# A change to a kernel

A Trainium2 kernel in raw Bass. Each change is traced through the code before it is run; then its result is given, and at the end why.

## The inputs

From the reference program:

~~~python
D_MODEL = 1024
BATCH = 1
SEQ = 128
DEPTH = 2
DEC_BATCH = 1
DEC_SEQ = 512
PAST_LEN = 128
GRID_W = 64
N_MIXERS = 2
N_DA = (DEPTH + 1) // 2
N_ML = DEPTH // 2
DA_HEADS = 8
DA_DK = 64
DA_DV = 2 * DA_DK
DA_QK = DA_HEADS * 2 * DA_DK
DA_V = DA_HEADS * DA_DV
ML_HEADS = 4
ML_DK = D_MODEL // 2 // ML_HEADS
ML_DV = D_MODEL // ML_HEADS
ML_QK = ML_HEADS * ML_DK
ML_V = ML_HEADS * ML_DV
ML_GATES = 2 * 2 * ML_HEADS
ML_IN = 2 * ML_QK + 2 * ML_V + ML_GATES
ML_CHUNK = 64
CONV_W = 3
D_FF = 2816
Q_BLOCK = 128
ROPE_THETA = 10000.0
ALPHA = (2 * DEPTH) ** 0.25
BETA = (8 * DEPTH) ** -0.25
EPS = 1e-5
kernel_name = 'hybrid_diffattn_mlstm_dit_step'
~~~

The reference program's inputs, by name, type and shape:

~~~text
x_prompt: float32 [1, 128, 1024]
x_sample: float32 [1, 512, 1024]
c: float32 [1, 1024]
cache_k: float32 [1, 1, 128, 8, 2, 64]
cache_v: float32 [1, 1, 128, 8, 128]
state_C: float32 [1, 1, 2, 4, 128, 256]
state_n: float32 [1, 1, 2, 4, 128]
state_m: float32 [1, 1, 2, 4]
c_ctx: float32 [1024]
ada_w: float32 [2, 1024, 6144]
ada_b: float32 [2, 6144]
ln_g: float32 [2, 2, 1024]
ln_b: float32 [2, 2, 1024]
da_w_qkv: float32 [1, 1024, 3072]
da_lam: float32 [1, 4, 64]
da_subln: float32 [1, 128]
da_w_o: float32 [1, 1024, 1024]
ml_w_in: float32 [1, 1024, 3088]
ml_conv_w: float32 [1, 3, 1024]
ml_conv_b: float32 [1, 1024]
ml_b_gate: float32 [1, 16]
ml_norm_w: float32 [1, 4, 256]
ml_w_out: float32 [1, 1024, 1024]
ffn_w_up: float32 [2, 1024, 5632]
ffn_conv_w: float32 [2, 3, 5632]
ffn_conv_b: float32 [2, 5632]
ffn_w_down: float32 [2, 2816, 1024]
~~~

## The kernel

This version passes the check below. Parts that the changes do not touch are left out, as marked.

~~~python
import math
from contextlib import ExitStack
import numpy as np
import concourse.bass as bass
from concourse import mybir
F32 = mybir.dt.float32
F32R = mybir.dt.float32r
ALU = mybir.AluOpType
ACT = mybir.ActivationFunctionType
AX = mybir.AxisListType
P = 128
D = 1024
KT = D // P
CTX, LAT = 128, 512
PAST = 128
C0, L0 = 0, CTX
TP = CTX + LAT
HALF = TP // 2
DFF = 2816
GH = DFF // P // 2
WMAX = GH * P
DA_HEADS, DK = 8, 64
ML_HEADS, MDK, MDV = 4, 128, 256
# ... lines 24 to 28 left out
QSCALE = DK ** -0.5
KSCALE = MDK ** -0.5
# ... lines 31 to 39 left out
PAD = 30
# ... lines 41 to 48 left out
V_MNW = V_SUB + 1
V_N0 = V_MNW + KT
V_M0 = V_N0 + 2 * ML_HEADS
V_BG = V_M0 + 2 * ML_HEADS
V_LAM = V_BG + 16
V_COND = V_LAM + 4 * DK
NV = V_COND + 2 * KT
# ... lines 56 to 65 left out
CUT = 6
# ... lines 67 to 76 left out
def _turn_uses():
    order = []
    for h in range(DA_HEADS):
# ... lines 80 to 86 left out
        if h:
            order.append(("r", h - 1))
    order += [("t", 5 * DA_HEADS - 1), ("r", DA_HEADS - 1)]
# ... lines 90 to 95 stand in the diff
    if what == "k":
# ... lines 97 to 100 left out
GR = 36
G_MAX, G_E0, G_MIN, G_WS = 0, 5, 10, 15
ABS_ROWS, A_ROWS, MAX_ROWS = 1, 2, 3
def _ml_uses():
    order = [("a", 0), ("a", 1), ("g", 0)]
    for h in range(ML_HEADS):
        if h:
            order.append(("t", 5 * h - 1))
        order += [("k", h), ("t", 5 * h)]
        if h:
            order.append(("c", h - 1))
        order.append(("t", 5 * h + 1))
        if h:
            order.append(("s", h - 1))
        order += [("n", h), ("t", 5 * h + 2), ("t", 5 * h + 3)]
    order += [("t", 5 * ML_HEADS - 1), ("c", ML_HEADS - 1), ("s", ML_HEADS - 1)]
    return {u: n for n, u in enumerate(order)}
MUSE = _ml_uses()
def _ml_unit(what, h):
# ... lines 120 to 128 left out
def hybrid_step(nc, a, o):
    ctx = ExitStack()
    with ctx:
        def sb(name, shape, dt=F32, scope=ctx):
            return scope.enter_context(nc.sbuf_tensor(name, shape, dt))
        def ps(name, shape, scope=ctx):
            return scope.enter_context(nc.psum_tensor(name, shape, F32))
        def sem(name):
            return ctx.enter_context(nc.semaphore(name))
        X = sb("X", [P, KT, TP])
# ... lines 139 to 143 left out
        vec = sb("vec", [P, NV])
        ident = sb("ident", [P, P])
        ones = sb("ones", [P, P])
        mean_w = sb("mean_w", [P, P])
        cond = sb("cond", [P, KT, 2])
# ... lines 149 to 161 left out
        h32 = [h32t[:, k, :] for k in range(2)]
# ... lines 163 to 186 left out
        with ExitStack() as s:
            O32 = sb("O32", [P, KT, TP], F32, s)
            v32 = sb("v32", [P, TP], F32, s)
            KW = TP + PAST
            KW = TP + PAST
# ... lines 192 to 213 left out
            lam = sb("lam", [P, 8], F32, s)
            lamp = sb("lamp", [P, 2, DK], F32, s)
        with ExitStack() as s:
# ... lines 217 to 242 stand in the diff
            mdn = sb("mdn", [P, 12], F32, s)
            Ar = sb("Ar", [P, TP], F32, s)
            hO = sb("hO", [P, 2, TP], F32, s)
            sig = sb("sig", [P, 2, TP], F32, s)
# ... lines 247 to 253 stand in the diff
            def decay(d, c0, c1):
                return spread[:, d, d * P + c0:d * P + c1]
# ... lines 256 to 276 left out
        with ExitStack() as s:
            mS = ps("mS", [P, 2, 512], s)
            mT = ps("mT", [P, 2, 512], s)
# ... lines 280 to 295 left out
        fw_used, frow_copied, frow_turned = sem("fw_used"), sem("frow_copied"), sem("frow_turned")
        mods_ready = sem("mods_ready")
        lw_landed = [sem(f"lw_landed{k}") for k in range(5)]
        lw_used, lrow_copied, lrow_turned, lmods_ready = (
            sem(n) for n in ("lw_used", "lrow_copied", "lrow_turned", "lmods_ready"))
        mur_ready, side_ready = sem("mur_ready"), sem("side_ready")
# ... lines 302 to 308 stand in the diff
            sem(n) for n in ("mu_done", "musq_ready", "sq_ready", "ss_ready", "va_done", "var_ready", "rstd_ready",
                             "rstd_psum", "xn_ready"))
        half_done, half_added, sx_half, ss_half, hh_hi, hh_lo = (
            sem(n) for n in ("half_done", "half_added", "sx_half", "ss_half", "hh_hi", "hh_lo"))
# ... lines 313 to 319 stand in the diff
        roped, qk_hi, qk_ready, v_hi = (sem(n) for n in ("roped", "qk_hi", "qk_ready", "v_hi"))
        kv_out = [sem("k_out"), sem("v_out")]
        ck_split, sc_part = sem("ck_split"), sem("sc_part")
# ... lines 323 to 335 stand in the diff
            return slice(c * HALF, (c + 1) * HALF)
# ... lines 337 to 481 left out
        def _(pool):
# ... lines 483 to 508 left out
            def out_split(base, n, width, first):
                for i in range(first, KT):
                    k = i % 2
                    c0 = CUT * P if i == first == 2 else 0
# ... lines 513 to 615 left out
        def _(pe):
            mm = nc.tensor.matmul
# ... lines 618 to 744 left out
            def ffn(layer, base, n):
                for half in range(2):
# ... lines 747 to 787 left out
                    else:
# ... lines 789 to 795 stand in the diff
            kept = condp[:, :, :].rearrange("p a b -> p (a b)")
            for _ in range(WARM):
                mm(pspare[:, 0, 0:KT * (PAD + 32)], ones[:, :], kept, start=True, stop=True)
            def qkv(v, ks):
                tile(v // 2, v % 2, ks)
            def scores(h, st):
# ... lines 802 to 806 left out
                if i == 4:
                    pe.wait_ge(qk_ready, 2 * h + 2)
                    spans = [(0, C0, C0 + CTX, 0), (640, C0, C0 + CTX, 1)]
                    q0 = C0
                else:
                    spans = [(512, L0 + 512, KW, 0), (0, L0, L0 + 512, 0), (1024, L0 + 384, KW, 1), (640, L0, L0 + 384, 1)]
# ... lines 813 to 997 left out
            flatT = mT[:, :, :].rearrange("p a b -> p (a b)")
            flatO = mO[:, :, :].rearrange("p a b -> p (a b)")
            def m_wait(use):
                if MUSE[use] > 0:
                    pe.wait_ge(mt_free, MUSE[use])
# ... lines 1003 to 1018 left out
            def gate_tables():
# ... lines 1020 to 1026 left out
                nc.tensor.transpose(flatT[:, 64 * G_WS:64 * G_WS + GR], gr[1][:, C0:C0 + CTX], ident[0:GR, 0:GR]).then_inc(mt_full, 1)
            def m_scores(h, st):
                i = QT[st]
                if st == 0:
                    pe.wait_ge(mk_ready, h + 1)
# ... lines 1032 to 1038 stand in the diff
                last.then_inc(ms_done, 1)
# ... lines 1040 to 1046 stand in the diff
                pe.wait_ge(pj_copied, MCOP + _ml_unit(f"v{w}", h) + 1)
                if w:
                    pe.wait_ge(mv_lo, 2 * h + 1)
                elif h > 0:
                    pe.wait_ge(mo_free, 3 * h)
                v = (h32 if h else hOt)[w]
                for c in range(5):
                    col = L0 + c * P if c < 4 else C0
# ... lines 1055 to 1068 stand in the diff
                    dv = slice(w * P, (w + 1) * P)
# ... lines 1070 to 1077 stand in the diff
                                      stop=(c == len(terms) - 1 and n == 2))
                last.then_inc(mo_full, 1)
            def m_states(h):
                pe.wait_ge(mt_free, MUSE["k", h] + 1)
                m_wait(("n", h))
# ... lines 1083 to 1099 left out
            def m_head(h):
# ... lines 1101 to 1146 left out
                early(1, range(0, 3))
# ... lines 1148 to 1153 stand in the diff
                    m_scores(h, 3)
# ... lines 1155 to 1171 left out
                else:
# ... lines 1173 to 1179 left out
                    m_turn(h, 3)
# ... lines 1181 to 1187 stand in the diff
                    last.then_inc(g_done, 1)
# ... lines 1189 to 1196 left out
        def _(act):
            fn = nc.scalar.activation
# ... lines 1199 to 1303 left out
            def ffn(layer, base):
                for half in range(2):
# ... lines 1306 to 1350 left out
                        acc_tiles(b, 2 * layer + 1, WMAX)
# ... lines 1352 to 1358 stand in the diff
                    last = fn(Hh[:, j, t0:t1], X[:, j, t0:t1], ACT.Identity, scale=la[:, j, m:m + 1], bias=lb[:, j, m:m + 1])
# ... lines 1360 to 1370 left out
            def exps(h, st):
# ... lines 1372 to 1374 left out
                for m in range(2):
                    last = fn(pr[idx % 2][:, m, 0:w], psS[:, 640 * m:640 * m + w], ACT.Exp, bias=sm[:, 2 + m:3 + m],
                              scale=QSCALE, accum_out=sm[:, 4 + m:5 + m])
# ... lines 1378 to 1464 left out
            def last_head(h):
# ... lines 1466 to 1483 left out
                turned(h, 3)
# ... lines 1485 to 1492 stand in the diff
            act.wait_ge(w_hi, 3)
# ... lines 1494 to 1507 left out
            acc_tiles(U_WO, 0, D, parted=True)
# ... lines 1509 to 1518 stand in the diff
            evac(U_MLIN // 2, 0, sx[:, :])
            act.wait_ge(g_done, 1)
            fn(gr[0], mT[0:GR, :, 0:HALF], ACT.Identity, bias=gbias[0:GR, :])
            fn(gr[1], mT[64:64 + GR, :, 0:HALF], ACT.Identity, bias=gbias[64:64 + GR, :]).then_inc(g_copied, 1)
            flat = mT[:, :, :].rearrange("p a b -> p (a b)")
# ... lines 1524 to 1530 left out
            def m_exps(h, st):
                n, i = 5 * h + st, QT[st]
                if n > 0:
                    act.wait_ge(ma_ready, n)
                if st == 0:
                    act.wait_ge(gq_ready, 1)
                    if h:
                        act.wait_ge(masked, 2 * h)
                    else:
# ... lines 1540 to 1550 stand in the diff
                act.wait_ge(mt_full, MUSE["a", 2 * h + d] + 1)
                nc.scalar.copy(decay(d, 0, 3 * P), flat[:, d * P:d * P + 3 * P]).then_inc(ab_ready, 1)
# ... lines 1553 to 1559 left out
            def m_rows_out():
                act.wait_ge(gate_steps, A_ROWS)
                for d in range(2):
                    act.dma_start(decay_rows[ML_HEADS * d:ML_HEADS * (d + 1), :], Ar[32 * d:32 * d + ML_HEADS, :]).then_inc(spread_in, 16)
            def m_turned(h, st):
                i = QT[st]
                act.wait_ge(mt_full, MUSE["t", 5 * h + st] + 1)
                if i == 4:
# ... lines 1568 to 1574 stand in the diff
                    act.wait_ge(mout_done, h)
                at, w = (C0, P) if part == 0 else (L0 + (part - 1) * 2 * P, 2 * P)
                nc.scalar.copy(hO[:, :, at:at + w], mO[:, :, 0:w]).then_inc(mo_free, 1)
            def m_silu(h, w):
                act.wait_ge(mconv, 2 * h + w + 1)
                fn(h32[w][:, :], h32[w][:, :], ACT.Silu).then_inc(msilu, 1)
            def m_q_hi(h):
                if h > 0:
                    act.wait_ge(ms_done, 5 * h)
                act.wait_ge(msilu, 2 * h + 1)
                nc.scalar.copy(mQh[:, :], h32[0][:, :]).then_inc(mq_hi, 1)
            def m_k_hi(h):
# ... lines 1587 to 1593 stand in the diff
                nc.scalar.copy(vc[:, w * P:(w + 1) * P], t[:, 4, :])
                nc.scalar.copy(mVh[:, :, w * P:(w + 1) * P], t).then_inc(mv_hi, 1)
            def m_load_c(h):
# ... lines 1597 to 1606 stand in the diff
                for d in range(2):
                    act.dma_start(o["state_C"][4 * d + h], cst[:, d, :]).then_inc(c_out, 16)
            def m_squares(h):
                act.wait_ge(mt_free, MUSE["c", h] + 1)
                fn(ss[:, :], hO[:, 0, :], ACT.Square)
                fn(rs[:, :, :].rearrange("p a b -> p (a b)"), hO[:, 1, :], ACT.Square).then_inc(msq_ready, 1)
# ... lines 1613 to 1626 left out
            def m_head(h):
                prev, last = h > 0, h + 1 == ML_HEADS
                def early(w):
                    if last:
                        mevac(f"o{w}", h, h32[w][:, :])
                    else:
                        act.wait_ge(mconv, 2 * h + 2 + w)
# ... lines 1634 to 1644 stand in the diff
                    m_turned(h, 0)
# ... lines 1646 to 1652 left out
                    m_rstd(h - 1)
# ... lines 1654 to 1659 stand in the diff
                    m_c_hi(h)
                    m_exps(h, 2)
                    early(0)
# ... lines 1663 to 1668 stand in the diff
                    early(1)
                    output_hi(O32m, mout_done, range(0, 4), per=2)
# ... lines 1671 to 1680 left out
                else:
# ... lines 1682 to 1691 left out
                        mevac("o0", h, sig[:, 0, :])
# ... lines 1693 to 1705 stand in the diff
            act.wait_ge(mconv, 1)
            evac(U_MLIN // 2, 1, sx[:, :], pairs=2)
            act.wait_ge(gate_steps, ABS_ROWS)
            fn(gr[2], gr[2], ACT.Exp, scale=-1.0)
            act.drain()
            fn(gr[2], gr[2], ACT.Ln, bias=1.0).then_inc(ln_ready, 1)
# ... lines 1712 to 1720 left out
            gate_exps()
# ... lines 1722 to 1727 stand in the diff
                act.wait_ge(mlast_done, w + 1)
                nc.scalar.copy(Hh[:, KT - 2 + w, :], O32m[:, KT - 2 + w, :]).then_inc(h_hi, 1)
            act.wait_ge(c_out, 32 * ML_HEADS)
# ... lines 1731 to 1735 left out
        def _(dve):
            tt, ts, stt = nc.vector.tensor_tensor, nc.vector.tensor_scalar, nc.vector.scalar_tensor_tensor
# ... lines 1738 to 1765 left out
            def copy_last():
                dve.wait_ge(lw_used, 4 * (NB - NP))
                nc.vector.tensor_copy(v32[:, L0:L0 + LAT], lrow).then_inc(lrow_copied, 1)
            def copy_block(half):
                dve.wait_ge(fw_used, 4 * RUN * (half + 1))
                nc.vector.tensor_copy(frow[:, :], pfrow[:, :]).then_inc(frow_copied, 1)
# ... lines 1772 to 1779 stand in the diff
                for m in range(2):
                    ts(la[:, :, m], b_scale, 1.0, None, ALU.add)
# ... lines 1782 to 1843 left out
            def layer_norm(n, base, gate, third=None):
# ... lines 1845 to 1879 left out
                def scale(j, i):
# ... lines 1881 to 2015 left out
# ... lines 2016 to 2024 stand in the diff
                dve.wait_ge(sc_done, 5 * h + st + 1)
                w = CTX if st == 0 else LAT + PAST
# ... lines 2027 to 2029 left out
                ts(sm[:, 2:4], sm[:, 0:2], -QSCALE, None, ALU.mult).then_inc(nmax_ready, 1)
# ... lines 2031 to 2156 left out
            def gate_columns():
# ... lines 2158 to 2161 left out
                for r, c in GCOL:
                    stt(out=gtmp[r:r + 4, :], in0=vec[r:r + 4, V_BG + c:V_BG + c + 4], scalar=1.0, in1=ident[r:r + 4, r:r + 4],
                        op0=ALU.mult, op1=ALU.mult, accum_out=gbias[r:r + 4, :])
                dve.drain()
# ... lines 2166 to 2182 stand in the diff
            dve.wait_ge(tri_in, 16)
            ts(mKh[:, TP:TP + P], ident[:, :], 1.0, None, ALU.mult)
            ts(mKl[:, TP:TP + P], ident[:, :], 0.0, None, ALU.mult)
            flat = mT[:, :, :].rearrange("p a b -> p (a b)")
            scan = nc.vector.tensor_tensor_scan
            lat, ctx_ = slice(L0, L0 + LAT), slice(C0, C0 + CTX)
            lat_rev, ctx_rev = slice(L0 + LAT - 1, L0 - 1, -1), slice(C0 + CTX - 1, None, -1)
            back = slice(32, GR)
            def gate_rows():
# ... lines 2192 to 2203 left out
                for span, rev in ((lat, lat_rev), (ctx_, ctx_rev)):
                    scan(O32m[back, 2, rev], ones[back, 0:1].to_broadcast([4, span.stop - span.start]), O32m[back, 0, rev], 0.0,
                         ALU.mult, ALU.add)
                dve.drain()
# ... lines 2208 to 2220 stand in the diff
                    last = tt(mst[r, :], O32m[r, 3, c:c + 1], O32m[r, 2, c:c + 1], ALU.add)
                last.then_inc(gate_steps, 1)
                dve.drain()
            def gate_tables():
                dve.wait_ge(mt_full, MUSE["g", 0] + 1)
# ... lines 2226 to 2230 left out
            def m_mask(h, d):
# ... lines 2232 to 2234 left out
                else:
                    dve.wait_ge(ab_ready, d + 1)
                t = (spread[:, d, :] if h else flat[:, 0:5 * P]).rearrange("p (i k) -> p i k", i=5)
                tt(am[:, d, :].rearrange("p (i k) -> p i k", i=5), t, trm[:, d, None, :].to_broadcast([P, 5, P]),
                   ALU.add).then_inc(masked if h else mt_free, 1)
            def m_combine(h, st):
# ... lines 2241 to 2254 stand in the diff
                    dve.drain()
                stt(out=mdn[:, 4:6], in0=mdn[:, 0:2], scalar=-1.0, in1=mdn[:, 0:2], op0=ALU.mult, op1=ALU.max)
# ... lines 2257 to 2261 left out
                if n > 0:
                    p = MUSE["t", n - 1]
                    dve.wait_ge(mt_full, p + 1)
                if i < 4:
# ... lines 2266 to 2275 stand in the diff
                    op1=ALU.add).then_inc(ma_ready, 1)
            def m_turned(h, st):
                i = QT[st]
                dve.wait_ge(mat_hi, 5 * h + st + 1)
                if i == 4:
# ... lines 2281 to 2287 stand in the diff
                if h > 1:
                    dve.wait_ge(mv_full, 2 * (h - 1) + w + 1)
                elif h == 1 and w == 1:
                    dve.wait_ge(mt_full, MUSE["k", 0] + 1)
                c = h32[w]
                tap = [col(V_MCW + KT * t + 4 * w + h) for t in range(3)]
                conv(c, sx, tap, col(V_MCB + 4 * w + h)).then_inc(mconv, 1)
            def m_q_lo(h):
                dve.wait_ge(mq_hi, 2 * h + 1)
                tt(mQl[:, :], h32[0][:, :], mQh[:, :].bitcast(F32), ALU.subtract)
# ... lines 2298 to 2304 stand in the diff
                t = mO[:, :, :].rearrange("p a b -> p (a b)")[:, 0:5 * P].rearrange("p (c q) -> p c q", c=5)
# ... lines 2306 to 2317 stand in the diff
                    x = hO[:, w, :].rearrange("p (a b) -> p a b", a=2)
                    last = stt(out=x, in0=mT[:, :, 0:HALF], scalar=-1.0 / MDV, in1=x, op0=ALU.mult, op1=ALU.add)
                last.then_inc(mt_free, 1)
            def last_centre(h):
                dve.wait_ge(mt_full, MUSE["c", h] + 1)
# ... lines 2323 to 2336 left out
            def m_final(h):
# ... lines 2338 to 2345 left out
                last.then_inc(mout_done, 1)
            def m_head(h):
                prev, last = h > 0, h + 1 == ML_HEADS
# ... lines 2349 to 2354 stand in the diff
                    m_c_lo(h)
# ... lines 2356 to 2358 left out
                    m_centre(h - 1)
# ... lines 2360 to 2365 stand in the diff
                    m_v_lo(h, 1)
                    m_turned(h, 0)
                    m_combine(h, 1)
                    m_c_lo(h)
                m_turned(h, 1)
# ... lines 2371 to 2378 stand in the diff
                    m_conv(h + 1, 1)
# ... lines 2380 to 2388 left out
            m_mask(0, 0)
# ... lines 2390 to 2395 stand in the diff
            last_centre(ML_HEADS - 1)
# ... lines 2397 to 2428 left out
def _layout(x):
# ... lines 2430 to 2434 left out
    order = [[t for j in range(h * GH, (h + 1) * GH) for t in (j, 2 * GH + j)] for h in range(2)]
# ... lines 2436 to 2438 left out
    vec = [cols(x["ada_b"])] + [cols(x["ln_g"]), cols(x["ln_b"])]
# ... lines 2440 to 2482 left out
~~~

## The check

Each version is built for the chip and then run in the instruction-level simulator with its race detector on. The run must end, and the outputs must be finite and agree with the reference within bounds. A version can fail by a data race, a semaphore race, a deadlock, NaN or inf, wrong values, a read of memory that it has not written, or a refusal by the build. The simulator fills memory that was never written with NaN and refuses most reads of bytes that still belong to an earlier tile.

## Change 1, to the kernel above

~~~diff
--- before.py
+++ after.py
@@ -90,6 +90,8 @@
     return {u: n for n, u in enumerate(order)}
 USE = _turn_uses()
 QT = (4, 0, 1, 2, 3)
+HL = LAT // 2
+NC = TP + P
 def _qkv_unit(what, h):
     if what == "q":
         return 3 * h - 1 if h else 0
@@ -217,26 +219,32 @@
             O32m = sb("O32m", [P, KT, TP], F32, s)
             mQh = sb("mQh", [P, TP], F32R, s)
             mQl = sb("mQl", [P, TP], F32R, s)
-            mKh = sb("mKh", [P, TP + P + 2], F32R, s)
-            mKl = sb("mKl", [P, TP + P + 2], F32R, s)
+            mKh = sb("mKh", [P, NC + 4], F32R, s)
+            mKl = sb("mKl", [P, NC + 4], F32R, s)
             mVh = sb("mVh", [P, 5, MDV], F32R, s)
             mVl = sb("mVl", [P, 5, MDV], F32R, s)
-            mCh = sb("mCh", [P, 2, MDV], F32R, s)
-            mCl = sb("mCl", [P, 2, MDV], F32R, s)
-            mAh = sb("mAh", [P, 6, 2 * P], F32R, s)
-            mAl = sb("mAl", [P, 6, 2 * P], F32R, s)
+            mCh = sb("mCh", [P, 4, MDV], F32R, s)
+            mCl = sb("mCl", [P, 4, MDV], F32R, s)
+            mAh = sb("mAh", [P, 4, 2 * P], F32R, s)
+            mAl = sb("mAl", [P, 4, 2 * P], F32R, s)
             mAph = sb("mAph", [P, P], F32R, s)
             mApl = sb("mApl", [P, P], F32R, s)
             with ExitStack() as g:
                 wgf = sb("wgf", [P, KT, 16], F32, g)
                 wgh = sb("wgh", [P, KT, GROWS], F32R, g)
                 wgl = sb("wgl", [P, KT, GROWS], F32R, g)
-            mW = sb("mW", [P, 2, LAT], F32, s)
-            mA = sb("mA", [P, 6 * P], F32, s)
+            mW = sb("mW", [P, 2, HL], F32, s)
+            mA = sb("mA", [P, 4 * P], F32, s)
+            with ExitStack() as g:
+                kws = sb("kws", [P, 2, HL], F32, g)
+                cst = sb("cst", [P, 2, MDV], F32, g)
+            kTh = sb("kTh", [P, 4, P], F32R, s)
+            kTl = sb("kTl", [P, 4, P], F32R, s)
             vc = sb("vc", [P, MDV + 2], F32, s)
             kw = sb("kw", [P, 2, P], F32, s)
             c0 = sb("c0", [P, 2, MDV], F32, s)
-            cst = c0
+            mref = sb("mref", [P, 8], F32, s)
+            nsum = sb("nsum", [P, 4], F32, s)
             spread = sb("spread", [P, 2, 5 * P], F32, s)
             am = sb("am", [P, 2, 5 * P], F32, s)
             gq = sb("gq", [P, 16, 2, ML_HEADS], F32, s)
@@ -247,7 +255,7 @@
             trm = sb("trm", [P, 2, P], F32, s)
             gnb = sb("gnb", [P, 1], F32, s)
             gbias = sb("gbias", [P, 1], F32, s)
-            gm0 = sb("gm0", [P, 1], F32, s)
+            gm0 = sb("gm0", [P, 3], F32, s)
             gtmp = sb("gtmp", [P, 4], F32, s)
             hOt = [hO[:, k, :] for k in range(2)]
             gr = [O32m[0:GR, k, :] for k in range(6)]
@@ -302,7 +310,7 @@
         coef_ready, x_scaled = sem("coef_ready"), sem("x_scaled")
         aw_used = sem("aw_used")
         row_copied, row_turned = sem("row_copied"), sem("row_turned")
-        cond_ready, cond_padded, ones_ready = sem("cond_ready"), sem("cond_padded"), sem("ones_ready")
+        cond_steps, ones_ready = sem("cond_steps"), sem("ones_ready")
         h_hi, h_ready = sem("h_hi"), sem("h_ready")
         o_ready, x_ready = sem("o_ready"), sem("x_ready")
         mu_done, musq_ready, sq_ready, ss_ready, va_done, var_ready, rstd_ready, rstd_psum, xn_ready = (
@@ -313,7 +321,7 @@
         conv_ready, silu_ready, prod_ready, g_hi, g_ready = (
             sem(n) for n in ("conv_ready", "silu_ready", "prod_ready", "g_hi", "g_ready"))
         out_done, y_ready = sem("out_done"), sem("y_ready")
-        lam_prod, lam_exp = sem("lam_prod"), sem("lam_exp")
+        lam_steps = sem("lam_steps")
         sc_done, nmax_ready, exp_ready, att_ready = (sem(n) for n in ("sc_done", "nmax_ready", "exp_ready", "att_ready"))
         t_full, t_free = sem("t_full"), sem("t_free")
         at_hi = sem("at_hi")
@@ -323,13 +331,13 @@
         ckc_hi = sem("ckc_hi")
         o_full, o_free, osq_ready, onorm, rms_ready = (
             sem(n) for n in ("o_full", "o_free", "osq_ready", "onorm", "rms_ready"))
-        (wg_in, wg_clear, tri_in, wgh_ready, wg_ready, g_done, g_copied, gate_steps, ln_ready, gx_ready,
+        (wg_in, wg_steps, tri_in, g_done, g_copied, gate_steps, ln_ready, gx_ready,
          gq_ready, ab_ready, mt_full, mt_free, ms_done, ma_ready, mk_ready, me_ready, mat_hi, mo_full, mo_free,
-         msq_ready, mrstd, mconv, msilu, mq_hi, mc_hi, c0_in, c0_split, mv_full, mv_hi, mv_lo, c_out, mout_done, sig_ready) = (
+         msq_ready, mrstd, mconv, msilu, mq_hi, mc_hi, c0_in, state_steps, state_casts, state_keys, state_sums, mv_full, mv_hi, mv_lo, c_out, mout_done, sig_ready) = (
             sem(n) for n in (
-                "wg_in", "wg_clear", "tri_in", "wgh_ready", "wg_ready", "g_done", "g_copied", "gate_steps", "ln_ready", "gx_ready", "gq_ready", "ab_ready", "mt_full", "mt_free", "ms_done", "ma_ready", "mk_ready",
+                "wg_in", "wg_steps", "tri_in", "g_done", "g_copied", "gate_steps", "ln_ready", "gx_ready", "gq_ready", "ab_ready", "mt_full", "mt_free", "ms_done", "ma_ready", "mk_ready",
                 "me_ready", "mat_hi", "mo_full", "mo_free", "msq_ready", "mrstd", "mconv", "msilu", "mq_hi",
-                "mc_hi", "c0_in", "c0_split", "mv_full", "mv_hi", "mv_lo", "c_out", "mout_done", "sig_ready"))
+                "mc_hi", "c0_in", "state_steps", "state_casts", "state_keys", "state_sums", "mv_full", "mv_hi", "mv_lo", "c_out", "mout_done", "sig_ready"))
         decay_rows = nc.dram_tensor("decay_rows", [2 * ML_HEADS, TP], F32).ap()
         block = ctx.enter_context(nc.Block())
         def cols_of(c):
@@ -789,7 +797,7 @@
                         with pe.Fori(1, KT // 2) as i:
                             down(i)
             pe.wait_ge(ones_ready, 1)
-            pe.wait_ge(cond_padded, 1)
+            pe.wait_ge(cond_steps, 2)
             ada_block(0)
             ada_block(1)
             ada_turn(0)
@@ -1032,7 +1040,10 @@
                 if h + st > 0:
                     pe.wait_ge(ma_ready, 5 * h + st)
                 q0 = C0 if i == 4 else L0 + i * P
-                spans = [(C0, C0 + CTX)] if i == 4 else [(L0, L0 + LAT), (L0 + LAT, L0 + LAT + P + 2)]
+                if st == 1:
+                    pe.wait_ge(state_keys, 3 * h + 2)
+                k_first = L0 + HL * (i // 2)
+                spans = [(C0, C0 + CTX)] if i == 4 else [(k_first, k_first + HL), (TP, NC + 4)]
                 for bank, (k0, k1) in enumerate(spans):
                     for n, (q, kk) in enumerate(((mQh, mKh), (mQh, mKl), (mQl, mKh))):
                         last = mm(mS[:, bank, 0:k1 - k0], q[:, q0:q0 + P], kk[:, k0:k1], start=(n == 0), stop=(n == 2))
@@ -1040,7 +1051,7 @@
             def m_turn(h, st):
                 pe.wait_ge(ma_ready, 5 * h + st + 1)
                 m_wait(("t", 5 * h + st))
-                for c in range(1 if st == 0 else 6):
+                for c in range(1 if st == 0 else 4):
                     last = nc.tensor.transpose(flatT[:, c * P:(c + 1) * P], mA[:, c * P:(c + 1) * P], ident[:, :])
                 last.then_inc(mt_full, 1)
             def m_turn_v(h, w):
@@ -1055,14 +1066,26 @@
                     last = nc.tensor.transpose(flatO[:, c * P:(c + 1) * P], v[:, col:col + P], ident[:, :])
                 last.then_inc(mv_full, 1)
             def m_turn_k(h):
+                pe.wait_ge(state_keys, 3 * h + 1)
                 m_wait(("k", h))
-                nc.tensor.transpose(flatT[:, 0:P], h32[1][:, C0:C0 + CTX], ident[:, :]).then_inc(mt_full, 1)
+                for c in range(4):
+                    nc.tensor.transpose(flatT[:, c * P:(c + 1) * P], kws[:, c // 2, (c % 2) * P:(c % 2 + 1) * P], ident[:, :])
+                nc.tensor.transpose(flatT[:, 4 * P:5 * P], h32[1][:, C0:C0 + CTX], ident[:, :]).then_inc(mt_full, 1)
+            def m_update(h):
+                pe.wait_ge(mt_free, MUSE["k", h] + 1)
+                pe.wait_ge(mv_lo, 2 * h + 2)
+                for d in range(2):
+                    for n, (k_, v_) in enumerate((k_, v_) for c in (2 * d, 2 * d + 1)
+                                                 for k_, v_ in ((kTh[:, c, :], mVh[:, c, :]), (kTh[:, c, :], mVl[:, c, :]),
+                                                                (kTl[:, c, :], mVh[:, c, :]))):
+                        last = mm(mS[:, d, HL:2 * HL], k_, v_, start=(n == 0), stop=(n == 5))
+                last.then_inc(state_sums, 1)
             def m_values(h, part):
                 pe.wait_ge(mt_free, MUSE["t", 5 * h + 2 * part] + 1)
                 if part == 0:
                     pe.wait_ge(mv_lo, 2 * h + 2)
                 if part == 1:
-                    pe.wait_ge(c0_split, h + 1)
+                    pe.wait_ge(state_keys, 3 * h + 3)
                 if h + part > 0:
                     pe.wait_ge(mo_free, 3 * h + part)
                 for w in range(2):
@@ -1070,8 +1093,10 @@
                     if part == 0:
                         terms = [(mVh[:, 4, dv], mVl[:, 4, dv], mAph[:, :], mApl[:, :])]
                     else:
-                        terms = [(mVh[:, c, dv], mVl[:, c, dv], mAh[:, c, :], mAl[:, c, :]) for c in range(4)]
-                        terms += [(mCh[:, d, dv], mCl[:, d, dv], mAh[:, 4 + d, :], mAl[:, 4 + d, :]) for d in range(2)]
+                        keys = ((0, 0), (1, 1)) if part == 1 else ((2, 0), (3, 1))
+                        terms = [(mVh[:, c, dv], mVl[:, c, dv], mAh[:, t, :], mAl[:, t, :]) for c, t in keys]
+                        states = ((0, 2), (3, 3)) if part == 1 else ((2, 2), (1, 3))
+                        terms += [(mCh[:, c, dv], mCl[:, c, dv], mAh[:, t, :], mAl[:, t, :]) for c, t in states]
                     for c, (vh, vl, th, tl) in enumerate(terms):
                         for n, (v_, t_) in enumerate(((vh, th), (vh, tl), (vl, th))):
                             last = mm(mO[:, w, 0:P if part == 0 else 2 * P], v_, t_, start=(c == 0 and n == 0),
@@ -1148,6 +1173,7 @@
                 if prev:
                     m_square_sum(h - 1)
                 m_values(h, 0)
+                m_update(h)
                 early(1, range(3, 5))
                 m_states(h)
                 if last:
@@ -1181,7 +1207,7 @@
                     unit("o1", h, FULL if h else range(4, 8))
             def gate_half(i, c):
                 if i == 0:
-                    pe.wait_ge(wg_ready, 1)
+                    pe.wait_ge(wg_steps, 3)
                 for j in FULL:
                     last = gates(j, (0, 1, 2), c)
                 if i:
@@ -1352,7 +1378,7 @@
                     else:
                         out_tiles(b, WMAX)
             act.wait_ge(vec_in, 16)
-            fn(cond[:, :, :].rearrange("p a b -> p (a b)"), vec[:, V_COND:V_COND + 2 * KT], ACT.Silu).then_inc(cond_ready, 1)
+            fn(cond[:, :, :].rearrange("p a b -> p (a b)"), vec[:, V_COND:V_COND + 2 * KT], ACT.Silu).then_inc(cond_steps, 1)
             def build(j):
                 act.wait_ge(xin[j], 16)
                 for t0, t1, m in SPANS:
@@ -1485,8 +1511,8 @@
                 exps(h, 4)
                 rms(h - 1)
             nc.scalar.preload_act_table_set("natural_log_exp_and_others")
-            act.wait_ge(lam_prod, 1)
-            fn(lam[:, 2:4], lam[:, 0:2], ACT.Exp).then_inc(lam_exp, 1)
+            act.wait_ge(lam_steps, 1)
+            fn(lam[:, 2:4], lam[:, 0:2], ACT.Exp).then_inc(lam_steps, 1)
             load_cache(0)
             copy_q(0)
             copy_kv(0, 0, h32[1])
@@ -1509,10 +1535,10 @@
             norm(0, h_tile, spare=U_FFN0)
             ffn(0, U_FFN0)
             act.wait_ge(wg_in, 16)
-            act.wait_ge(wg_clear, 1)
+            act.wait_ge(wg_steps, 1)
             for r, c in GCOL:
                 last = nc.scalar.copy(wgh[:, :, r:r + 4], wgf[:, :, c:c + 4])
-            last.then_inc(wgh_ready, 1)
+            last.then_inc(wg_steps, 1)
             norm(1, h_tile, spare=U_MLIN)
             act.wait_ge(w_hi, U_MLIN + 3 - 2 * away[0])
             split(U_MLIN // 2 + 1, 1, free=U_MLIN)
@@ -1540,11 +1566,11 @@
                         act.wait_ge(mt_free, MUSE["a", 1] + 1)
                 for d in range(2):
                     bias = gq[:, G_MAX + i, d, h:h + 1]
-                    at = 0 if i == 4 else i * P
-                    if i < 4 and d == 0 and i > 0:
-                        fn(mW[:, 0, 0:i * P], decay(0, 0, i * P), ACT.Exp, bias=bias)
-                    if i < 4 and d == 1 and i < 3:
-                        fn(mW[:, 1, (i + 1) * P:LAT], decay(1, i * P, 3 * P), ACT.Exp, bias=bias)
+                    at = 0 if i == 4 else i % 2 * P
+                    if i < 4 and d == 0 and i % 2:
+                        fn(mW[:, 0, 0:P], decay(0, (i - 1) * P, i * P), ACT.Exp, bias=bias)
+                    if i < 4 and d == 1 and i % 2 == 0:
+                        fn(mW[:, 1, P:2 * P], decay(1, i * P, (i + 1) * P), ACT.Exp, bias=bias)
                     last = fn(mW[:, d, at:at + P], am[:, d, i * P:(i + 1) * P], ACT.Exp, bias=bias)
                 last.then_inc(me_ready, 1)
             def m_ab(h, d):
@@ -1568,7 +1594,7 @@
                     nc.scalar.copy(mAph[:, :], flat[:, 0:P]).then_inc(mat_hi, 1)
                 else:
                     c = (i % 2) * P
-                    nc.scalar.copy(mAh[:, :, c:c + P], flat[:, 0:6 * P].rearrange("p (c q) -> p c q", c=6)).then_inc(mat_hi, 1)
+                    nc.scalar.copy(mAh[:, :, c:c + P], flat[:, 0:4 * P].rearrange("p (c q) -> p c q", c=4)).then_inc(mat_hi, 1)
             def m_out(h, part):
                 act.wait_ge(mo_full, 3 * h + part + 1)
                 if part == 0 and h > 0:
@@ -1587,7 +1613,7 @@
                 n0 = vec[:, V_N0:V_N0 + 2 * ML_HEADS].rearrange("p (d h) -> p d h", d=2)[:, :, h]
                 act.wait_ge(msilu, 2 * h + 2)
                 nc.scalar.copy(mKh[:, 0:TP], h32[1][:, :])
-                nc.scalar.copy(mKh[:, TP + P:TP + P + 2], n0).then_inc(mq_hi, 1)
+                nc.scalar.copy(mKh[:, NC:NC + 4:3], n0).then_inc(mq_hi, 1)
             def m_v_hi(h, w):
                 act.wait_ge(mv_full, 2 * h + w + 1)
                 t = mO[:, :, :].rearrange("p a b -> p (a b)")[:, 0:5 * P].rearrange("p (c q) -> p c q", c=5)
@@ -1597,10 +1623,22 @@
                 act.dma_start(c0[:, :, :], a["state_C"][:, h]).then_inc(c0_in, 16)
             def m_c_hi(h):
                 act.wait_ge(c0_in, 16 * (h + 1))
-                nc.scalar.copy(mCh[:, :, :], c0[:, :, :]).then_inc(mc_hi, 1)
+                nc.scalar.copy(mCh[:, 0:2, :], c0[:, :, :]).then_inc(mc_hi, 1)
+            def m_state_weights(h):
+                act.wait_ge(state_steps, 2 * h + 1)
+                for d in range(2):
+                    fn(kws[:, d, :], spread[:, d, d * HL:(d + 1) * HL], ACT.Exp, bias=mref[:, 2 + d:3 + d])
+                fn(mref[:, 6:8], mref[:, 4:6], ACT.Exp).then_inc(state_casts, 1)
+            def m_keys_hi(h):
+                act.wait_ge(mt_full, MUSE["k", h] + 1)
+                nc.scalar.copy(kTh[:, :, :], flat[:, 0:4 * P].rearrange("p (c k) -> p c k", c=4)).then_inc(state_casts, 1)
+            def m_state_hi(h):
+                act.wait_ge(state_steps, 2 * h + 2)
+                nc.scalar.copy(mCh[:, 2:4, :], c0[:, :, :]).then_inc(state_casts, 1)
             def m_states(h):
                 act.wait_ge(mt_full, MUSE["n", h] + 1)
-                act.wait_ge(c0_split, h + 1)
+                if h:
+                    act.wait_ge(c_out, 32 * h)
                 nc.scalar.copy(nst[:, :, h:h + 1], mT[:, :, MDV:MDV + 1])
                 nc.scalar.copy(cst[:, :, :], mT[:, :, 0:MDV]).then_inc(mt_free, 1)
                 act.drain()
@@ -1634,11 +1672,12 @@
                         mevac("qk"[w], h + 1, sx[:, :])
                 if prev:
                     act.wait_ge(mk_ready, h + 1)
+                    m_state_weights(h)
                     mevac("v0", h, h32[0][:, :], src=mO)
                     m_exps(h, 0)
                     m_turned(h - 1, 4)
                     m_exps(h, 1)
-                    act.wait_ge(mt_full, MUSE["k", h] + 1)
+                    m_keys_hi(h)
                     mevac("v1", h, h32[1][:, :])
                     m_out(h - 1, 2)
                     m_c_hi(h)
@@ -1654,6 +1693,7 @@
                 else:
                     m_v_hi(h, 0)
                     m_exps(h, 0)
+                    m_keys_hi(h)
                     m_v_hi(h, 1)
                     m_exps(h, 1)
                     m_turned(h, 0)
@@ -1663,6 +1703,7 @@
                     m_turned(h, 1)
                 m_exps(h, 3)
                 m_states(h)
+                m_state_hi(h)
                 if last:
                     m_out(h, 0)
                     m_turned(h, 2)
@@ -1693,13 +1734,14 @@
                     m_q_hi(h + 1)
                     m_turned(h, 3)
                     m_k_hi(h + 1)
-                    act.wait_ge(c_out, 32 * (h + 1))
+                    act.wait_ge(state_keys, 3 * h + 3)
                     m_load_c(h + 1)
                     mevac("o1", h, sig[:, 1, :])
             def gate_exps():
                 act.wait_ge(gate_steps, MAX_ROWS)
-                m0 = gm0[0:GR, :]
-                fn(gr[4][:, L0:TP], gr[3][:, L0:TP], ACT.Exp, scale=-1.0, bias=m0)
+                for i in range(2):
+                    t = slice(L0 + HL * i, L0 + HL * (i + 1))
+                    fn(gr[4][:, t], gr[3][:, t], ACT.Exp, scale=-1.0, bias=gm0[0:GR, 1 + i:2 + i])
                 fn(gr[4][:, 0:L0], gr[3][:, 0:L0], ACT.Exp, scale=-1.0)
                 fn(gr[5], gr[5], ACT.Exp, scale=-1.0)
                 fn(gr[1][:, C0:C0 + CTX], Ar[0:GR, C0:C0 + CTX], ACT.Exp, bias=gnb[0:GR, :]).then_inc(gx_ready, 1)
@@ -1722,6 +1764,7 @@
             m_ab(0, 1)
             m_rows_out()
             mevac("o0", 0, sig[:, 0, :])
+            m_state_weights(0)
             for h in range(ML_HEADS):
                 m_head(h)
             for w in range(2):
@@ -1772,8 +1815,8 @@
             def pad_cond(t):
                 nc.vector.memset(t[:, :, :], 0.0)
                 dve.drain()
-                dve.wait_ge(cond_ready, 1)
-                nc.vector.tensor_copy(t[:, :, PAD:PAD + 2], cond[:, :, :]).then_inc(cond_padded, 1)
+                dve.wait_ge(cond_steps, 1)
+                nc.vector.tensor_copy(t[:, :, PAD:PAD + 2], cond[:, :, :]).then_inc(cond_steps, 1)
             def first_bias():
                 dve.wait_ge(vec_in, 16)
                 b_shift, b_scale = (vec[:, V_ADAB + w * KT:V_ADAB + (w + 1) * KT] for w in range(2))
@@ -2016,9 +2059,9 @@
             lv = vec[:, V_LAM:V_LAM + 4 * DK].rearrange("p (a b) -> p a b", a=4)
             tt(lamp[:, :, :], lv[:, 0:4:2, :], lv[:, 1:4:2, :], ALU.mult)
             dve.drain()
-            nc.vector.tensor_reduce(lam[:, 0:2], lamp[:, :, :], AX.X, ALU.add).then_inc(lam_prod, 1)
+            nc.vector.tensor_reduce(lam[:, 0:2], lamp[:, :, :], AX.X, ALU.add).then_inc(lam_steps, 1)
             ts(lam[:, 6:7], vec[:, V_SUB:V_SUB + 1], 1.0 - LAM_INIT, None, ALU.mult)
-            dve.wait_ge(lam_exp, 1)
+            dve.wait_ge(lam_steps, 2)
             stt(out=lam[:, 4:5], in0=lam[:, 3:4], scalar=-LAM_INIT, in1=lam[:, 2:3], op0=ALU.add, op1=ALU.subtract)
             dve.drain()
             def nmax(h, st):
@@ -2166,17 +2209,19 @@
                 for d in range(2):
                     r, c = 32 * d, V_M0 + ML_HEADS * d
                     stt(out=gtmp[r:r + 4, :], in0=vec[r:r + 4, c:c + 4], scalar=1.0, in1=ident[r:r + 4, r:r + 4],
-                        op0=ALU.mult, op1=ALU.mult, accum_out=gm0[r:r + 4, :])
+                        op0=ALU.mult, op1=ALU.mult, accum_out=gm0[r:r + 4, 0:1])
+                dve.drain()
+                ts(gm0[:, 1:3], gm0[:, 0:1].to_broadcast([P, 2]), 1.0, None, ALU.mult)
                 dve.drain()
             dve.wait_ge(wg_in, 16)
             nc.vector.memset(wgl[:, :, :].bitcast(F32), 0.0)
             dve.drain()
-            ts(wgh[:, :, :], wgl[:, :, :].bitcast(F32), 0.0, None, ALU.mult).then_inc(wg_clear, 1)
+            ts(wgh[:, :, :], wgl[:, :, :].bitcast(F32), 0.0, None, ALU.mult).then_inc(wg_steps, 1)
             gate_columns()
-            dve.wait_ge(wgh_ready, 1)
+            dve.wait_ge(wg_steps, 2)
             for r, c in GCOL:
                 last = tt(wgl[:, :, r:r + 4], wgf[:, :, c:c + 4], wgh[:, :, r:r + 4].bitcast(F32), ALU.subtract)
-            last.then_inc(wg_ready, 1)
+            last.then_inc(wg_steps, 1)
             layer_norm(1, U_MLIN - KT, 5 * KT, third=U_MLIN + 2)
             nc.vector.memset(vc[:, MDV:MDV + 2], 1.0)
             nc.vector.memset(gnb[:, :], 0.0)
@@ -2208,13 +2253,16 @@
                 tt(Ar[0:GR, :], gr[1], b, ALU.subtract).then_inc(gate_steps, 1)
                 dve.drain()
                 mx = gr[3]
-                scan(mx[:, lat], Ar[0:GR, lat], Ar[0:GR, lat], gm0[0:GR, :], ALU.max, ALU.max)
+                scan(mx[:, lat], Ar[0:GR, lat], Ar[0:GR, lat], gm0[0:GR, 0:1], ALU.max, ALU.max)
                 scan(mx[:, ctx_], Ar[0:GR, ctx_], Ar[0:GR, ctx_], 0.0, ALU.max, ALU.max)
                 dve.drain()
-                scan(O32m[back, 3, lat_rev], Ar[back, lat_rev], Ar[back, lat_rev], gm0[back, :], ALU.max, ALU.max)
+                scan(O32m[back, 3, lat_rev], Ar[back, lat_rev], Ar[back, lat_rev], gm0[back, 0:1], ALU.max, ALU.max)
                 scan(O32m[back, 3, ctx_rev], Ar[back, ctx_rev], Ar[back, ctx_rev], 0.0, ALU.max, ALU.max)
                 dve.drain()
                 tt(gr[5], mx, b, ALU.add)
+                for d, c in ((0, L0 + HL - 1), (1, L0 + HL)):
+                    r = slice(32 * d, 32 * d + 4)
+                    nc.vector.tensor_copy(gm0[r, 2 - d:3 - d], O32m[r, 3, c:c + 1])
                 for d, c in ((0, C0 + CTX - 1), (1, C0)):
                     r = slice(32 * d, 32 * d + 4)
                     ts(gnb[r, :], O32m[r, 3, c:c + 1], -1.0, math.log(KSCALE), ALU.mult, ALU.add)
@@ -2241,14 +2289,15 @@
                 n, i = 5 * h + st, QT[st]
                 dve.wait_ge(me_ready, n + 1)
                 dve.wait_ge(ms_done, n + 1)
-                w = [(0, P), (0, P)] if i == 4 else [(0, (i + 1) * P), (i * P, LAT)]
+                w = [(0, P), (0, P)] if i == 4 else [(0, (i % 2 + 1) * P), (i % 2 * P, HL)]
                 for d in range(2):
                     a_, b_ = w[d]
                     stt(out=mW[:, d, a_:b_], in0=mS[:, 0, a_:b_], scalar=KSCALE, in1=mW[:, d, a_:b_], op0=ALU.mult, op1=ALU.mult,
                         accum_out=mdn[:, d:d + 1])
                 e0 = gq[:, G_E0 + i, :, h]
                 if i < 4:
-                    tt(mdn[:, 2:4], e0, mS[:, 1, P:P + 2], ALU.mult)
+                    n_first = P + 2 * (i // 2)
+                    tt(mdn[:, 2:4], e0, mS[:, 1, n_first:n_first + 2], ALU.mult)
                 dve.drain()
                 if i < 4:
                     tt(mdn[:, 0:2], mdn[:, 0:2], mdn[:, 2:4], ALU.add)
@@ -2266,10 +2315,10 @@
                     tt(mdn[:, 8:10], mdn[:, 6:8], e0, ALU.mult)
                     dve.drain()
                     for d in range(2):
-                        ts(mA[:, (4 + d) * P:(5 + d) * P], mS[:, 1, 0:P], mdn[:, 8 + d:9 + d], None, ALU.mult)
-                    if i < 3:
-                        ts(mA[:, (i + 1) * P:LAT], mW[:, 1, (i + 1) * P:LAT], mdn[:, 7:8], None, ALU.mult)
-                d0 = 0 if i == 4 else i * P
+                        ts(mA[:, (2 + d) * P:(3 + d) * P], mS[:, 1, 0:P], mdn[:, 8 + d:9 + d], None, ALU.mult)
+                    if i % 2 == 0:
+                        ts(mA[:, P:HL], mW[:, 1, P:HL], mdn[:, 7:8], None, ALU.mult)
+                d0 = 0 if i == 4 else i % 2 * P
                 ts(mA[:, 0:d0 + P], mW[:, 0, 0:d0 + P], mdn[:, 6:7], None, ALU.mult)
                 dve.drain()
                 stt(out=mA[:, d0:d0 + P], in0=mW[:, 1, d0:d0 + P], scalar=mdn[:, 7:8], in1=mA[:, d0:d0 + P], op0=ALU.mult,
@@ -2281,7 +2330,7 @@
                     tt(mApl[:, :], flat[:, 0:P], mAph[:, :].bitcast(F32), ALU.subtract).then_inc(mt_free, 1)
                 else:
                     c = (i % 2) * P
-                    tt(mAl[:, :, c:c + P], flat[:, 0:6 * P].rearrange("p (c q) -> p c q", c=6),
+                    tt(mAl[:, :, c:c + P], flat[:, 0:4 * P].rearrange("p (c q) -> p c q", c=4),
                        mAh[:, :, c:c + P].bitcast(F32), ALU.subtract).then_inc(mt_free, 1)
             def m_conv(h, w):
                 dve.wait_ge(pj_copied, MCOP + _ml_unit("qk"[w], h) + 1)
@@ -2298,7 +2347,7 @@
             def m_k_lo(h):
                 n0 = vec[:, V_N0:V_N0 + 2 * ML_HEADS].rearrange("p (d h) -> p d h", d=2)[:, :, h]
                 dve.wait_ge(mq_hi, 2 * h + 2)
-                tt(mKl[:, TP + P:TP + P + 2], n0, mKh[:, TP + P:TP + P + 2].bitcast(F32), ALU.subtract)
+                tt(mKl[:, NC:NC + 4:3], n0, mKh[:, NC:NC + 4:3].bitcast(F32), ALU.subtract)
                 tt(mKl[:, 0:TP], h32[1][:, :], mKh[:, 0:TP].bitcast(F32), ALU.subtract).then_inc(mk_ready, 1)
             def m_v_lo(h, w):
                 dve.wait_ge(mv_hi, 2 * h + w + 1)
@@ -2306,12 +2355,53 @@
                 tt(mVl[:, :, w * P:(w + 1) * P], t, mVh[:, :, w * P:(w + 1) * P].bitcast(F32), ALU.subtract).then_inc(mv_lo, 1)
             def m_c_lo(h):
                 dve.wait_ge(mc_hi, h + 1)
-                tt(mCl[:, :, :], c0[:, :, :], mCh[:, :, :].bitcast(F32), ALU.subtract).then_inc(c0_split, 1)
+                tt(mCl[:, 0:2, :], c0[:, :, :], mCh[:, 0:2, :].bitcast(F32), ALU.subtract)
+            def m_state_max(h):
+                m0 = vec[:, V_M0:V_M0 + 2 * ML_HEADS].rearrange("p (d h) -> p d h", d=2)[:, :, h]
+                for d in range(2):
+                    nc.vector.tensor_reduce(mref[:, d:d + 1], spread[:, d, d * HL:(d + 1) * HL], AX.X, ALU.max)
+                dve.drain()
+                tt(mref[:, 0:2], mref[:, 0:2], m0, ALU.max)
+                dve.drain()
+                ts(mref[:, 2:4], mref[:, 0:2], -1.0, None, ALU.mult)
+                tt(mref[:, 4:6], m0, mref[:, 0:2], ALU.subtract).then_inc(state_steps, 1)
+            def m_keys(h):
+                n0 = vec[:, V_N0:V_N0 + 2 * ML_HEADS].rearrange("p (d h) -> p d h", d=2)[:, :, h]
+                dve.wait_ge(state_casts, 3 * h + 1)
+                for d in range(2):
+                    t = L0 + HL * d
+                    last = stt(out=kws[:, d, :], in0=h32[1][:, t:t + HL], scalar=KSCALE, in1=kws[:, d, :], op0=ALU.mult,
+                               op1=ALU.mult, accum_out=nsum[:, d:d + 1])
+                last.then_inc(state_keys, 1)
+                tt(nsum[:, 2:4], n0, mref[:, 6:8], ALU.mult)
+                dve.drain()
+                tt(nsum[:, 2:4], nsum[:, 2:4], nsum[:, 0:2], ALU.add)
+                dve.drain()
+                for d in range(2):
+                    ts(mKh[:, NC + 2 - d:NC + 3 - d], nsum[:, 2 + d:3 + d], 1.0, None, ALU.mult)
+                dve.drain()
+                for d in range(2):
+                    c = slice(NC + 2 - d, NC + 3 - d)
+                    last = tt(mKl[:, c], nsum[:, 2 + d:3 + d], mKh[:, c].bitcast(F32), ALU.subtract)
+                last.then_inc(state_keys, 1)
+            def m_state_sum(h):
+                dve.wait_ge(state_sums, h + 1)
+                for d in range(2):
+                    last = stt(out=c0[:, d, :], in0=c0[:, d, :], scalar=mref[:, 6 + d:7 + d], in1=mS[:, d, HL:2 * HL],
+                               op0=ALU.mult, op1=ALU.add)
+                last.then_inc(state_steps, 1)
+            def m_state_lo(h):
+                dve.wait_ge(state_casts, 3 * h + 3)
+                tt(mCl[:, 2:4, :], c0[:, :, :], mCh[:, 2:4, :].bitcast(F32), ALU.subtract).then_inc(state_keys, 1)
             def m_weights(h):
                 dve.wait_ge(mt_full, MUSE["k", h] + 1)
                 for d in range(2):
-                    last = ts(kw[:, d, :], flat[:, 0:P], gq[:, G_WS, d, h:h + 1], None, ALU.mult)
-                last.then_inc(mt_free, 1)
+                    ts(kw[:, d, :], flat[:, 4 * P:5 * P], gq[:, G_WS, d, h:h + 1], None, ALU.mult)
+                dve.wait_ge(state_casts, 3 * h + 2)
+                if h:
+                    dve.wait_ge(c_out, 32 * h)
+                tt(kTl[:, :, :], flat[:, 0:4 * P].rearrange("p (c k) -> p c k", c=4), kTh[:, :, :].bitcast(F32),
+                   ALU.subtract).then_inc(mt_free, 1)
             def m_centre(h):
                 dve.wait_ge(mt_full, MUSE["c", h] + 1)
                 for w in range(2):
@@ -2349,6 +2439,8 @@
                 if prev:
                     m_mask(h, 0)
                     m_mask(h, 1)
+                    m_state_max(h)
+                    m_keys(h)
                     m_turned(h - 1, 4)
                     m_combine(h, 0)
                     m_weights(h)
@@ -2360,6 +2452,7 @@
                     m_v_lo(h, 1)
                 else:
                     gate_tables()
+                    m_keys(h)
                     m_v_lo(h, 0)
                     m_combine(h, 0)
                     m_weights(h)
@@ -2371,8 +2464,10 @@
                 m_combine(h, 2)
                 if not last:
                     m_conv(h + 1, 0)
+                m_state_sum(h)
                 if prev:
                     m_final(h - 1)
+                m_state_lo(h)
                 m_turned(h, 2)
                 m_combine(h, 3)
                 if not last:
@@ -2390,6 +2485,7 @@
             m_q_lo(0)
             m_k_lo(0)
             m_mask(0, 1)
+            m_state_max(0)
             for h in range(ML_HEADS):
                 m_head(h)
             m_turned(ML_HEADS - 1, 4)
~~~

### Trace

**1. The diff, in order.**
- Constants: HL=256, NC=768.
- SBUF: mKh/mKl get 772 columns; mCh/mCl 4 slots; mAh/mAl 4; mW and mA shrink. kws and cst sit in a closed scope whose bytes kTh and kTl reuse. mref, nsum and gm0 columns are new.
- Semaphores: cond_steps, lam_steps and wg_steps merge older ones. state_steps, state_casts, state_keys and state_sums are new; c0_split goes.
- PE: m_scores takes half the keys; m_turn does 4 blocks; m_turn_k 5; m_update is new, into mS[:, d, 256:512]; m_values has new terms.
- ACT: m_exps halves; m_state_weights, m_keys_hi, m_state_hi; new c_out and state_keys waits; gate_exps with two biases.
- DVE: gm0 copies, m_combine ranges, m_state_max, m_keys, m_state_sum, m_state_lo, m_weights with kTl.

**2. Merged semaphores.** Can different increments meet one wait? cond_steps: ACT makes 1, DVE waits 1 and makes 2, PE waits 2. lam_steps: DVE 1, ACT after 1 makes 2, DVE waits 2. wg_steps: DVE 1, ACT 2, DVE after `wait_ge(wg_steps, 2)` makes 3. Each step waits for its predecessor, so these are chains.

**3. New counts.** state_steps comes only from DVE (2h+1 max, 2h+2 sum). state_casts comes only from ACT: 3h+1 weights, 3h+2 keys, 3h+3 state. state_keys comes only from DVE: 3h+1, 3h+2 in m_keys and 3h+3 in m_state_lo. For h=0 these give 1,2,3; h=1 gives 4,5,6; h=3 gives 10,11,12. The waits use the same formulas.

**4. Aliasing.** kws is 2·256·4 = 2048 bytes and so is cst; kTh and kTl are 2048 each, so kTh lies on kws and kTl on cst if the freed bytes are handed out in order. ACT writes kTh after `mt_full, MUSE["k", h] + 1`, when all four kws transposes are done. Next head's kws write waits state_steps 2h+3, and DVE reaches it after m_state_sum(h) waited state_sums h+1, so PE has finished with kTh. kTl is written after c_out 32h; cst is written after mt_full of "n", issued on PE after m_update. The c_out count is exact: head h's two DMAs come only after m_states(h), behind m_update and hence m_weights(h). These close.

**5. First reads.** For h=0, ACT's copy fills spread columns 0:384 (d=0) and 128:512 (d=1). m_state_max reads 0:256 and 256:512, after m_mask(0,1) waited ab_ready 2. It is written. The weight-matrix scope under mW, mA and kws is free after g_done, which ACT waited before.

**6. Normaliser columns.** NC:NC+4:3 names 768 and 771 (n0 of d=0, d=1). m_keys writes 770 for d=0 and 769 for d=1. Tiles 0,1 read P,P+1 = (n0 d0, sum d1); tiles 2,3 read P+2,P+3 = (sum d0, n0 d1). The state slots (0,3) and (2,1) agree. gm0 column 2 gets d=0's maximum at L0+255 and column 1 gets d=1's at L0+256, matching gate_exps.

**7. mW and mA ranges.** Tile 0: d=0 writes 0:128, d=1 writes 0:128 and 128:256; the combine reads (0,128) and (0,256). Tile 3: d=0 writes both blocks, d=1 writes 128:256; reads are (0,256) and (128,256). mA is covered in 4 blocks: two score blocks and two query blocks. No unwritten read.

**8. Deadlock?** m_turn_k waits state_keys 3h+1. DVE's m_keys needs state_casts 3h+1, which needs m_state_max, already behind it in DVE order. m_state_lo needs ACT past m_exps(h,3) (ma_ready 5h+3, made by combine 2) and m_states(h). PE reaches those with update waits (mt_free of "k", mv_lo 2h+2) that DVE meets before combine 2. m_state_sum follows m_conv(h+1,0), which frees ACT's early(1). No cycle shows in the printed lines.

**9. c0.** m_state_sum overwrites c0 in place after DVE's own m_c_lo, which waited mc_hi. The reload waits state_keys 3h+3. m_values part 1 waits 3h+3 too, which covers m_c_lo's lost increment.

**10. Can ACT and DVE meet in an mT bank?** m_keys_hi reads flat 0:512, bank 0. DVE's kw reads 512:640, bank 1. The kTl read of bank 0 waits state_casts 3h+2. Closed.

**11. mS: m_update against m_combine(h,2).** m_update writes mS[:, d, 256:512] for d=0,1: banks 0 and 1, all partitions. m_combine reads mS[:, 0, 0:256] and mS[:, 1, 0:132], the same banks. In PE order m_scores(h,2) has to stand in omitted lines before `early(1, range(0, 3))`, since that line runs on without a gap to m_states and then m_scores(h,3). What holds m_update until combine(h,2) has read? Its own waits are mt_free of "k" and mv_lo 2h+2, both met before combine 1 in head 0. m_values(h,0) waits mt_free of turn 5h and mo_free. m_square_sum(h-1), by slot order, needs turn 5h+1 freed, which DVE does before m_combine(h,2). None needs ma_ready 5h+3. So PE may write banks 0 and 1 while DVE reads them. The Trainium skill's PSUM page says TensorE writing and VectorE reading one bank and quadrant collide even at disjoint columns, and that guarding is by bank.

**12. The reverse side.** m_scores(h,3) waits ma_ready 5h+3 and writes mS columns 0:256 and 0:132. DVE increments that in combine(h,2) and only later runs m_state_sum(h), reading mS[:, d, 256:512]. PE has no wait on state_steps. In head 3 there is no m_conv between, so the sum read comes directly after combine 2 while PE goes m_update, m_states, m_scores(3,3). ms_done orders only the next combine. The bytes are disjoint, the banks are not.

**13. Has_written.** start=True in m_update clears bank bits while no scores group is open, and scores(3) starts anew after state_sums' group ended. Values survive; the fault is only the simultaneous bank access.

**14. Space and legality.** mCh/mCl add 4096 and mAh/mAl take 4096 away; mW and mA lose 3072, kTh/kTl add 4096. Growth is about 1.1 KiB; the total cannot be formed. m_state_sum takes one PSUM tensor and c0 from SBUF, legal. The fp32r widths 256 and 132 are within a bank.

**15. Weighing.** Counts, aliasing and arithmetic hold in the printed lines. What remains is the unordered use of mS banks 0 and 1 by m_update against combine 2, and by m_scores(h,3) against m_state_sum. It bites if the accesses overlap or if the detector judges by bank; if it judges by bytes alone, the version would pass. The forecast is a PSUM bank conflict, with considerable room for a pass.

Verdict before the run: it fails with a data race (chance of passing: 45 in 100).

### Result

The version failed with a data race.

~~~text
PsumBankConflict: PSUM bank conflict (core 0): DVE READ(mS) and the earlier PE WRITE(mS) both use PSUM bank 2, partitions 0-31, and nothing orders them: the earlier instruction is PE instruction #6170 and engine DVE is only synchronized with PE instructions through #6142.
Prior Instruction I-8017 :  PE Matmult out=[dt.float32@mS_set+256:[[1024, 128], [1, 256]]] in=[dt.float32r@mVh_set+256:[[1280, 128], [1, 256]], dt.float32r@kTh_set+128:[[512, 128], [1, 128]]] start_tensor_calc=False stop_tensor_calc=False tile_size=(128, 128) tile_position=(0, 0) 
Current Instruction I-15458 : DVE TensorScalarPtr wait:S[ms_done]>=3 out=[dt.float32@mW_set:[[512, 128], [1, 256]], dt.float32@mdn_set:[[12, 128], [1, 1]]] in=[dt.float32@mS_set:[[1024, 128], [1, 256]], 0.08838834764831845, dt.float32@mW_set:[[512, 128], [1, 256]]] op0=AluOpType.mult reverse0=False op1=AluOpType.mult reverse1=False apply_transpose=False is_tensor_scalar_addr=False is_scalar_tensor_tensor=True is_tensor_tensor_scan=False negate_second_output=False 
~~~

## Trying a fix

Step 11 names it: `ms_done` >= 3 marks `m_combine(0, 2)`, and the prior PE matmul is `m_update(0)`, writing bank 2. Step 12's reverse, `m_scores(h, 3)` against `m_state_sum(h)`, needs mending too. The wait `ma_ready` 5h+3 supplies one order, `state_steps` 2h+2 the other.

~~~diff
--- before.py
+++ after.py
@@ -1043,4 +1043,6 @@
                 if st == 1:
                     pe.wait_ge(state_keys, 3 * h + 2)
+                if st == 3:
+                    pe.wait_ge(state_steps, 2 * h + 2)
                 k_first = L0 + HL * (i // 2)
                 spans = [(C0, C0 + CTX)] if i == 4 else [(k_first, k_first + HL), (TP, NC + 4)]
@@ -1073,4 +1075,5 @@
                 nc.tensor.transpose(flatT[:, 4 * P:5 * P], h32[1][:, C0:C0 + CTX], ident[:, :]).then_inc(mt_full, 1)
             def m_update(h):
+                pe.wait_ge(ma_ready, 5 * h + 3)
                 pe.wait_ge(mt_free, MUSE["k", h] + 1)
                 pe.wait_ge(mv_lo, 2 * h + 2)
@@ -1174,6 +1177,6 @@
                     m_square_sum(h - 1)
                 m_values(h, 0)
+                early(1, range(3, 5))
                 m_update(h)
-                early(1, range(3, 5))
                 m_states(h)
                 if last:
~~~

Both bank uses become ordered. `m_update` moves next to `m_states`, which already waits for `m_turned(h, 1)`; `m_combine(h, 2)` follows that directly, so the new wait should close no cycle. The `state_steps` wait needs `m_conv(h + 1, 0)` first, likely fed by projections issued earlier. The remaining risk is a deadlock through left-out lines, or a second fault in the aliased `kws`, `cst` and `spread` that the conflict hid. Chance of passing: 77 in 100.

The patched version passed the check.

The run bears out that ordering both pairs satisfies the check; the patched version was not run on a chip. The patch cures the fault. It gives up overlap: `m_update` waits for the end of `m_combine(h, 2)`, and `m_scores(h, 3)` for `m_state_sum(h)`, before the last head also behind `m_conv(h + 1, 0)`. Neither the second wait nor the move was tested alone.

## Why change 1 failed

The rule that decides, bank by bank rather than byte by byte, is in the message and in the Trainium skill's PSUM page. Before the change the printed writer of `mS` was `m_scores`, paced by `ma_ready`, with `ms_done` ahead of the reads. A chip would be harmed if the two overlap in time: the page gives error 1004 and wrong data for colliding reads. Not run on a chip.

The trace in hindsight. The trace's forecast was right, and Step 11 decided it. One detail of Step 11 is off: `m_combine(h, 2)` works on tile 1 and reads `mS[:, 1, 0:130]`, not 0:132, which is the width that `m_scores` writes. The bank is the same, so its conclusion stands.

Step 11 inferred the place of `m_scores(h, 2)` from left-out lines, and the message's `ms_done` wait fits it. Step 4 rested on an assumed hand-out of freed bytes, and Step 8 on partly unprinted orders. The result settles the doubt of Step 15: the checker judges by bank.

Step 12's second fault was not reported by the failing run, which stopped at the first. In the patched version the wait on `state_steps` orders that pair, so no run shows the second fault by itself.

To carry over. When a change parks a new matmul result in the spare columns of a PSUM bank already in use, check that the new write and the read of its result are each ordered, before or after, against every other engine's access to that bank and quadrant; disjoint columns do not help.
